# A change to a kernel

A Trainium2 kernel in raw Bass. Each change is traced through the code before it is run; then its result is given, and at the end why.

## The inputs

From the reference program:

~~~python
D_MODEL = 1024
BATCH = 1
SEQ = 1024
DEPTH = 1
GLA_HEADS = 4
GLA_DK = 64
GLA_DV = 128
GLA_KEY_W = GLA_HEADS * GLA_DK
GLA_VAL_W = GLA_HEADS * GLA_DV
GLA_GATE_RANK = 16
GLA_GATE_NORMALIZER = 16.0
GLA_CHUNK = 64
POOL_GROUPS = 4
POOL_WINDOWS = (2, 4, 8, 16)
POOL_W = D_MODEL // 2
POOL_GW = POOL_W // POOL_GROUPS
IN_WIDTHS = (GLA_KEY_W, GLA_KEY_W, GLA_VAL_W, GLA_VAL_W, GLA_GATE_RANK, POOL_W, D_MODEL, D_MODEL)
D_IN = sum(IN_WIDTHS)
N_GROUPS = 4
EXPERTS_PER_GROUP = 8
N_EXPERTS = N_GROUPS * EXPERTS_PER_GROUP
TOP_K_IN_GROUP = 2
D_EXPERT = 256
MOE_BLOCK = 128
NORM_EPS = 1e-6
MIX_WIDTH = D_MODEL
CONV_WIDTH = MIX_WIDTH // 2
ATTN_HEADS = 8
HEAD_DIM = (MIX_WIDTH - CONV_WIDTH) // ATTN_HEADS
ATTN_WIDTH = ATTN_HEADS * HEAD_DIM
CONV_K = 3
DILATED_CONFIGS = ((128, 1), (512, 4), (2048, 16))
Q_BLOCK = 128
NUM_BUCKETS = 32
MAX_DISTANCE = 1024
EPS = 1e-6
NEG = -1e30
_drawn_inputs = setup_inputs
def setup_inputs(seed=0):
    out = dict(first_inputs(seed))
    for name, value in second_inputs(seed + 1).items():
        if name != "x":
            out[name + "_2"] = value
    return out
def setup_inputs(seed=0):
    import zlib
    import numpy as np
    out = dict(_drawn_inputs(seed))
    spreads = {}
    factors = {'b_router_group': 7.763,
     'b_router_expert': 3.416,
     'conv_b_2': 8.0,
     'q_norm_w_2': 8.0,
     'k_norm_w_2': 8.0,
     'rel_bias_2': 3.091}
    for name, (base, spread) in spreads.items():
        noise = np.random.default_rng([zlib.crc32(name.encode()), seed]).standard_normal(out[name].shape)
        drawn = base * np.exp(spread * noise) if base else spread * noise
        out[name] = __import__('jax').numpy.asarray(drawn.astype(out[name].dtype))
    for name, factor in factors.items():
        out[name] = (out[name] * factor).astype(out[name].dtype)
    return out
~~~

## The kernel

This version passes the check below. Parts that the changes do not touch are left out, as marked.

~~~python
import numpy as np
import concourse.bass as bass
from concourse import mybir
F32 = mybir.dt.float32
F32R = mybir.dt.float32r
BF16 = mybir.dt.bfloat16
I32 = mybir.dt.int32
U32 = mybir.dt.uint32
ALU = mybir.AluOpType
ACTF = mybir.ActivationFunctionType
AX_X = mybir.AxisListType.X
P = 128
T = 1024
D = 1024
NT = T // P
KC = D // P
EPS = 1e-6
NEG = -1e30
NE = 32
NOV = 15
ROWS = (NE + NOV) * P
NGA = 384
NGB = 512
KB = 1024
# ... lines 25 to 47 left out
    def bucket(rel):
        n = np.abs(rel)
        nf = np.maximum(n, 1).astype(np.float32)
        large = 8 + (np.log(nf / np.float32(8)) / np.float32(np.log(1024 / 8)) * np.float32(8)).astype(np.int32)
        return np.where(rel > 0, 16, 0) + np.where(n < 8, n, np.minimum(large, 15))
    da = np.arange(NGA) - 191
    m = np.arange(NGB) - 255
    mult = np.concatenate([(np.abs(da) <= 64).astype(int), (np.abs(m) <= 64).astype(int) + (m % 4 == 0)])
# ... lines 56 to 62 left out
class Sem:
    def __init__(self, nc, name):
        self.s = nc.alloc_semaphore(name)
        self.n = 0
class Build:
    def __init__(self, nc):
        self.nc = nc
        self.pe, self.act, self.dve, self.pool, self.sp = nc.tensor, nc.scalar, nc.vector, nc.gpsimd, nc.sync
        self.engines = [self.pe, self.act, self.dve, self.pool, self.sp]
        self.sem = {k: Sem(nc, "s_" + k) for k in ("pe", "act", "dve", "pool")}
        self.memo = {}
        self.dsem = {}
        self.base = (nc.sbuf_base + 31) // 32 * 32
        self.psum = nc.alloc_psum_tensor("ps", [P, 8, 512], F32)
        self.free = [[] for _ in range(8)]
        self.nbank = 0
    def sb(self, name, shape, dt, off):
        return self.nc.alloc_sbuf_tensor_at(name, shape, dt, offset=self.base + off)
    def wait(self, eng, *toks):
        for t in toks:
            if t is None:
                continue
            if isinstance(t, list):
                self.wait(eng, *t)
                continue
            s, v = t
            key = (id(eng), id(s))
            if self.memo.get(key, 0) < v:
                eng.wait_ge(s.s, v)
                self.memo[key] = v
    def inc(self, ins, s, d=1):
        ins.then_inc(s.s, d)
        s.n += d
        return (s, s.n)
    def P(self, ins):
        return self.inc(ins, self.sem["pe"])
    def A(self, ins):
        return self.inc(ins, self.sem["act"])
    def V(self, ins):
        return self.inc(ins, self.sem["dve"])
    def G(self, ins):
        return self.inc(ins, self.sem["pool"])
    def dma(self, eng, slot, out, in_, **kw):
        if slot not in self.dsem:
            self.dsem[slot] = Sem(self.nc, "d_" + slot)
        return self.inc(eng.dma_start(out, in_, **kw), self.dsem[slot], 16)
    def banks(self, n):
        if self.nbank % 8 + n > 8:
            self.nbank += 8 - self.nbank % 8
        b = self.nbank % 8
        self.nbank += n
        for j in range(b, b + n):
            self.wait(self.pe, self.free[j])
            self.free[j] = []
        return b
    def release(self, b, n, *toks):
        for j in range(b, b + n):
            self.free[j] = self.free[j] + list(toks)
    def barrier(self, engines=None):
        toks = [(s, s.n) for s in self.sem.values() if s.n]
        for e in engines or self.engines:
            self.wait(e, toks)
def fa(ap, dims):
    return bass.AP(ap.tensor, ap.offset, [list(ap.ap[0])] + [list(d) for d in dims])
class Stream:
    def __init__(self, b, name, tiles, raw, hi, lo, guard=()):
        self.b, self.tiles, self.name = b, tiles, name
        self.raw = [b.sb(f"{name}_raw{i}", [P, 8, 256], F32, o) for i, o in enumerate(raw)]
        self.hi = [b.sb(f"{name}_hi{i}", [P, 8, 256], F32R, o) for i, o in enumerate(hi)]
        self.lo = [b.sb(f"{name}_lo{i}", [P, 8, 256], F32R, o) for i, o in enumerate(lo)]
        self.guard = list(guard)
        self.loaded, self.split_tok, self.used = {}, {}, {}
        self.nl = self.ns = 0
    def load(self):
        i = self.nl
        if i >= len(self.tiles):
            return
        self.nl += 1
        b, n = self.b, len(self.raw)
        b.wait(b.sp, self.guard if i == 0 else None, self.split_tok.get(i - n))
        toks = []
        for j, (k0, k1, c0, c1, src) in enumerate(self.tiles[i]):
            toks.append(b.dma(b.sp, f"{self.name}{i % n}_{j}", self.raw[i % n][:, k0:k1, c0:c1], src))
        self.loaded[i] = toks
    def split(self):
        i = self.ns
        if i >= len(self.tiles):
            return
        self.ns += 1
        b, n, m = self.b, len(self.raw), len(self.hi)
        kk = max(t[1] for t in self.tiles[i])
        cc = max(t[3] for t in self.tiles[i])
        raw, hi, lo = self.raw[i % n][:, 0:kk, 0:cc], self.hi[i % m][:, 0:kk, 0:cc], self.lo[i % m][:, 0:kk, 0:cc]
        b.wait(b.act, self.loaded[i], self.used.get(i - m))
        ta = b.A(b.act.activation(hi, raw, ACTF.Copy))
        b.wait(b.dve, self.loaded[i], self.used.get(i - m), ta)
        tv = b.V(b.dve.tensor_tensor(lo, raw, hi, ALU.subtract))
        self.split_tok[i] = [ta, tv]
    def ahead(self, i):
        while self.ns < min(i + 2, len(self.tiles)):
            self.split()
            self.load()
    def parts(self, i):
        m = len(self.hi)
        return self.hi[i % m], self.lo[i % m]
def col_tile(w, c0, width=256):
    src = w[:, c0:c0 + width].rearrange("(k p) n -> p k n", p=P)
    return [(0, src.shape[1], 0, width, src)]
def build(nc, a, out, meta):
    at = meta
    b = Build(nc)
    pe, act, dve, pool, sp = b.pe, b.act, b.dve, b.pool, b.sp
    ps = b.psum
    wait = b.wait
# ... lines 177 to 193 left out
    stat = b.sb("stat", [P, 96], F32, o)
    o += 384
    assert o <= 15 * KB
    def cs(name):
        n, w = at[name]
        return cst[:, n:n + w]
    ident = cs("ident")
# ... lines 201 to 215 left out
    def dram(name, shape, dt=F32):
        return nc.dram_tensor(name, shape, dt).ap()
    sgd = dram("sgd", [2 * D, T])
    h2d = dram("h2d", [T, D])
# ... lines 220 to 225 left out
    ycd = dram("ycd", [2, 512, T])
    def rstd_chain(ss, n, scale):
        wait(dve, (b.sem["act"], b.sem["act"].n), (b.sem["dve"], b.sem["dve"].n))
        t = b.V(dve.tensor_scalar(ss, ss, scale, EPS, ALU.mult, ALU.add))
        wait(dve, t)
        t = b.V(dve.reciprocal(ss, ss))
        wait(act, t)
        return b.A(act.activation(ss, ss, ACTF.Sqrt))
# ... lines 234 to 246 left out
    tiles = [col_tile(w_in, 1552), col_tile(w_in, 1808), col_tile(w_in, 1536, 128), col_tile(w_in, 0), col_tile(w_in, 256),
             col_tile(w_in, 512), col_tile(w_in, 768), col_tile(w_in, 1024), col_tile(w_in, 1280)]
    tiles += [col_tile(w_in, 2064 + 256 * i) for i in range(8)]
    for i in range(4):
        tiles.append([(0, 4, 0, 256, a["w_gla_branch"][:, 256 * i:256 * i + 256].rearrange("(k p) n -> p k n", p=P)),
                      (4, 8, 0, 256, a["w_pool_branch"][:, 256 * i:256 * i + 256].rearrange("(k p) n -> p k n", p=P))])
    tiles += [col_tile(a["w_out"], 256 * i) for i in range(4)]
    st = Stream(b, "wA", tiles, [79 * KB, 87 * KB], [95 * KB, 111 * KB], [103 * KB, 119 * KB])
    t_x = [b.dma(sp, f"x{i}", xt[i][:], a["x"][i * P:(i + 1) * P, :]) for i in range(2)]
    st.load()
# ... lines 257 to 263 left out
    for j in range(NOV):
        t_yz = b.dma(pool, "yz", yd[(NE + j) * P:(NE + j + 1) * P, :], zt[:])
    def split_evac(src, hi, lo, *toks):
        wait(act, *toks)
        ta = b.A(act.activation(hi, src, ACTF.Copy))
        wait(dve, *toks, ta)
        tv = b.V(dve.tensor_tensor(lo, src, hi, ALU.subtract))
        return ta, tv
    tsq = []
    for i in range(NT):
        wait(act, t_x[i], tsq[i - 2] if i >= 2 else None)
        s2 = xs[i % 2]
        tsq.append(b.A(act.activation(s2[:], xt[i][:], ACTF.Square, accum_out=stat[:, i:i + 1])))
        if i % 4 == 3:
            t_r = rstd_chain(stat[:, i - 3:i + 1], 4, 1.0 / D)
            wait(dve, t_r, t_g1)
    wait(dve, t_r)
    t_up = []
    wait(dve, t_c)
# ... lines 283 to 289 left out
        bk = b.banks(2)
# ... lines 291 to 295 left out
        src = ps[:, bk:bk + 2, :].rearrange("p b (k t) -> p (b k) t", t=P)
        ta, tv = split_evac(src, hhi[:, :, i * P:(i + 1) * P], hlo[:, :, i * P:(i + 1) * P], t)
# ... lines 298 to 302 left out
    def mm3_channels(W, c0, H, kk, k0=0, koff=0):
        bk = b.banks(2)
        (whi, wlo), (xhi, xlo) = W, H
        for k in range(kk):
            for j, (w, x) in enumerate(((whi, xhi), (whi, xlo), (wlo, xhi))):
                for half in range(2):
                    last = pe.matmul(ps[:, bk + half, :], w[:, k0 + k, c0:c0 + P],
                                     x[:, koff + k, half * 512:(half + 1) * 512],
                                     start=(k == 0 and j == 0), stop=(k == kk - 1 and j == 2))
        return bk, b.P(last)
    def mm3_tokens(W, lhs):
        bk = b.banks(1)
        for k in range(KC):
            for j, (x, w) in enumerate(((0, 0), (0, 1), (1, 0))):
                last = pe.matmul(ps[:, bk, 0:256], lhs(x, k), W[w][:, k, :],
                                 start=(k == 0 and j == 0), stop=(k == KC - 1 and j == 2))
        return bk, b.P(last)
    H1 = (hhi, hlo)
    def wait_parts(i):
        wait(pe, st.split_tok[i])
    n = 0
    t_uT, t_q, t_k, t_v, t_rg = [], [], [], [], []
    for tt in range(2):
# ... lines 326 to 333 left out
        st.used[n] = t
# ... lines 335 to 337 left out
    bk, t = mm3_channels(st.parts(n), 0, H1, KC)
    st.used[n] = t
# ... lines 340 to 345 left out
    for dst, toks in ((qT, t_q), (kT, t_k)):
# ... lines 347 to 354 left out
        st.used[n] = t
# ... lines 356 to 374 left out
        st.used[n] = t
# ... lines 376 to 389 left out
        st.used[n] = t
# ... lines 391 to 409 left out
        last = pe.matmul(ps[:, zb + i // 2, (i % 2) * 256:(i % 2) * 256 + 256], alow[0:17, i * P:(i + 1) * P], wa[0:17, :],
                         start=True, stop=True)
# ... lines 412 to 422 left out
    t2 = b.V(dve.tensor_scalar(gf, z, 0.0, None, ALU.min))
# ... lines 424 to 472 left out
        def inc_at(c, hp):
            col = ((c - 4 * c4) // 2) * 256 + hp * P
            return ib + c % 2, col
# ... lines 476 to 517 left out
        def o_(h, lo=0, hi=P):
            return ps[lo:hi, ob + h % 2, (h // 2) * P:(h // 2 + 1) * P]
# ... lines 520 to 543 left out
    def gla_turn(i, t):
        tb = b.banks(1)
        wait(pe, t)
        for h in range(4):
            last = pe.transpose(ps[:, tb, h * P:(h + 1) * P], osc[i % 2][:, h * P:(h + 1) * P], ident)
        t = b.P(last)
        os_free[i % 2] = t
        ta, tv = split_evac(ps[:, tb, :].rearrange("p (h t) -> p h t", h=4), ohi[:, :, i * P:(i + 1) * P],
                            olo[:, :, i * P:(i + 1) * P], t)
        b.release(tb, 1, ta, tv)
        t_oT.extend([ta, tv])
# ... lines 555 to 591 left out
        bk = b.banks(2)
        wait(pe, t)
        for half in range(2):
# ... lines 595 to 597 left out
        src = ps[:, bk:bk + 2, :].rearrange("p b t -> p (b t)")
        wait(act, t)
        ta = b.A(act.activation(mhi[:, g, :], src, ACTF.Copy, scale=vecs[:, g:g + 1]))
        wait(dve, t, ta)
        tv = b.V(dve.scalar_tensor_tensor(mlo[:, g, :], src, vecs[:, g:g + 1], mhi[:, g, :], ALU.mult, ALU.subtract))
        b.release(bk, 2, ta, tv)
        t_mix += [ta, tv]
    ghi = b.sb("ghi", [P, KC, T], F32R, 127 * KB)
    glo = b.sb("glo", [P, KC, T], F32R, 159 * KB)
    sg = [[b.sb(f"sg{s}{i}", [P, T], F32, 191 * KB + (2 * s + i) * 4 * KB) for i in range(2)] for s in range(2)]
    b.barrier((act, dve, sp))
    t_sgl, sgfree = {}, {}
    def sg_load(m):
        for s in range(2):
            wait(sp, sgfree.get(m - 2), t_sg[m + 8 * s])
            t_sgl[m, s] = b.dma(sp, f"sgl{s}{m % 2}", sg[s][m % 2][:], sgd[(m + 8 * s) * P:(m + 8 * s + 1) * P, :])
    wait(sp, t_sg)
    sg_load(0)
    sg_load(1)
    wait(pe, t_oT, t_mix)
    t_g = []
    for tt in range(4):
        st.ahead(n)
        wait_parts(n)
        for mm in range(2):
            m = 2 * tt + mm
            by, t1 = mm3_channels(st.parts(n), mm * P, (ohi, olo), 4)
# ... lines 625 to 639 left out
        st.used[n] = t2
        n += 1
    t_P2 = t2
    x1 = b.sb("x1", [P, NT, D], F32, 15 * KB)
    wait(sp, t_P2)
    t_xr = b.dma(sp, "xr", x1[:], a["x"].rearrange("(i p) d -> p i d", p=P))
    wait(pe, t_g)
    t_x1 = [[] for _ in range(NT)]
    for tt in range(4):
        st.ahead(n)
        wait_parts(n)
        for i in range(NT):
            bk, t = mm3_tokens(st.parts(n), lambda x, k: (ghi, glo)[x][:, k, i * P:(i + 1) * P])
            wait(dve, t, t_xr)
            dst = x1[:, i, tt * 256:tt * 256 + 256]
            t2 = b.V(dve.tensor_tensor(dst, dst, ps[:, bk, 0:256], ALU.add))
            b.release(bk, 1, t2)
            t_x1[i].append(t2)
        st.used[n] = t
        n += 1
    t_P3 = t
    h2 = [b.sb(f"h2{i}", [P, D], F32, 47 * KB + i * 4 * KB) for i in range(2)]
    h2T = [b.sb(f"h2T{i}", [P, KC, P], F32, 55 * KB + i * 4 * KB) for i in range(2)]
    g2b = b.sb("g2b", [P, D], F32, 63 * KB)
    wr = b.sb("wr", [P, KC, 36], F32, 67 * KB)
    brb = b.sb("brb", [P, 36], F32, 68 * KB + 512)
    ro = 69 * KB
    def rt(name, shape, dt=F32):
        nonlocal ro
        nb = 4
        for s in shape[1:]:
            nb *= s
        nb = (nb + 31) // 32 * 32
        if ro < 79 * KB < ro + nb:
            ro = 201 * KB
        x = b.sb(name, shape, dt, ro)
        ro += nb
        assert ro <= 207 * KB
        return x
    pers = 199 * KB
    dsti = b.sb("dsti", [P, NT, 2], I32, pers)
    wgt = b.sb("wgt", [P, NT, 2], F32, pers + 64)
    rowi = b.sb("rowi", [P, NE + NOV], I32, pers + 128)
    rowt = b.sb("rowt", [NE + NOV, P], F32, pers + 384)
    ovi = b.sb("ovi", [1, 32], I32, pers + 1024)
    NW = 5
    ew = [[b.sb(f"ew{j}_{s}", [P, 8, 256] if s < 2 else [P, 2, D], F32, 79 * KB + j * 24 * KB + s * 8 * KB) for s in range(3)]
          for j in range(NW)]
    ew_free, t_ew = {}, {}
    def e_load(e, j):
        wait(sp, ew_free.get(j))
        src = [a["w_exp_gate"], a["w_exp_up"], a["w_exp_down"]]
        toks = []
        for s in range(3):
            w = src[s][e] if isinstance(e, int) else src[s][bass.ds(e, 1), :, :].rearrange("o d n -> (o d) n")
            toks.append(b.dma(sp, f"{b.tag}ew{j}_{s}", ew[j][s][:], w.rearrange("(p k) n -> p k n", p=P)))
        return toks
    b.tag = ""
    wait(sp, t_P3, t_P2)
    t_wr = [b.dma(sp, "wr", wr[:], a["w_router"].rearrange("(k p) n -> p k n", p=P)),
            b.dma(sp, "brb", brb[:], a["b_router"].partition_broadcast(P)),
            b.dma(sp, "g2b", g2b[:], a["norm2_g"].partition_broadcast(P))]
    for e in range(NW):
        t_ew[e] = e_load(e, e)
    for e in (act, dve, pool, sp):
        wait(e, t_P3, t_yz, t_tab0)
    for i in range(NT):
        wait(act, t_x1[i], (b.sem["act"], b.sem["act"].n - 1))
        b.A(act.activation(h2[i % 2][:], x1[:, i, :], ACTF.Square, accum_out=stat[:, 48 + i:49 + i]))
    t_r = rstd_chain(stat[:, 48:56], 8, 1.0 / D)
    lb = b.banks(1)
    lg = ps[:, lb, :].rearrange("p (i n) -> p i n", i=NT)
    wait(dve, t_r, t_wr)
    h2free, hTfree = [None, None], [None, None]
    t_h2d = []
    for i in range(NT):
        wait(dve, h2free[i % 2])
        t = b.V(dve.scalar_tensor_tensor(h2[i % 2][:], x1[:, i, :], stat[:, 48 + i:49 + i], g2b[:], ALU.mult, ALU.mult))
        wait(pool, t)
        td = b.dma(pool, f"h2d{i % 2}", h2d[i * P:(i + 1) * P, :], h2[i % 2][:])
        t_h2d.append(td)
        bk = 1 + 2 * (i % 3) + lb if False else None
        bk = b.banks(2)
        if bk <= lb < bk + 2:
            bk = b.banks(2)
        wait(pe, t)
        for k in range(KC):
            last = pe.transpose(ps[:, bk + k // 4, (k % 4) * P:(k % 4 + 1) * P], h2[i % 2][:, k * P:(k + 1) * P], ident)
        t = b.P(last)
        h2free[i % 2] = [t, td]
        wait(act, t, hTfree[i % 2])
        ta = b.A(act.activation(h2T[i % 2][:], ps[:, bk:bk + 2, :].rearrange("p b (k t) -> p (b k) t", t=P), ACTF.Copy))
        b.release(bk, 2, ta)
        wait(pe, ta, t_wr)
        for k in range(KC):
            last = pe.matmul(lg[:, i, 0:36], h2T[i % 2][:, k, :], wr[:, k, :], start=(k == 0), stop=(k == KC - 1))
        hTfree[i % 2] = t_lg = b.P(last)
    L = rt("L", [P, NT, 36])
    G8 = rt("G8", [P, NT, 8])
    M8 = rt("M8", [P, NT, 8])
# ... lines 740 to 763 left out
    def V(ins):
        t = b.V(ins)
        wait(dve, t)
        return t
    wait(dve, t_lg, t_wr)
    V(dve.tensor_tensor(L[:], lg[:, :, 0:36], fa(brb[:], [(0, NT), (1, 36)]), ALU.add))
    b.release(lb, 1, (b.sem["dve"], b.sem["dve"].n))
    V(dve.memset(G8[:], -3.0e38))
    V(dve.tensor_copy(G8[:, :, 0:4], L[:, :, 0:4]))
    for i in range(NT):
        V(dve.max(M8[:, i, :], G8[:, i, :]))
# ... lines 775 to 840 left out
    t_dst = V(dve.tensor_copy(dsti[:], r12[:].rearrange("p j i -> p i j")))
# ... lines 842 to 845 left out
    V(dve.tensor_scalar(bf[:, 0:16], bf[:, 0:16], float(NE - 1), None, ALU.min))
    V(dve.tensor_copy(ovi[:, 0:16], bf[:, 0:16]))
    t_ov = V(dve.tensor_copy(ovi[:, 16:17], i1[:, 31:32]))
    wait(pool, t_dst, t_tab0, t_c)
    tokc = cs("tok")
    t_sc = []
    for i in range(NT):
        for j in range(2):
# ... lines 854 to 857 left out
            t_sc.append(b.inc(ins, b.dsem[sl], 16))
    wait(sp, t_sc)
    t_rt = b.dma(sp, "rowt", rowt[:], tab.rearrange("(b p) n -> b (p n)", p=P))
    wait(pe, t_rt)
# ... lines 862 to 864 left out
    t_row = b.V(dve.tensor_copy(rowi[:], ps[:, tb, 0:NE + NOV]))
    b.release(tb, 1, t_row)
    xg = [b.sb(f"xg{i}", [P, D], F32, 47 * KB + i * 4 * KB) for i in range(3)]
    xT = [b.sb(f"xT{i}", [P, KC, P], F32, 59 * KB + i * 4 * KB) for i in range(2)]
    ya = [b.sb(f"ya{i}", [P, D], F32, 67 * KB + i * 4 * KB) for i in range(2)]
    sgm = [b.sb(f"sgm{i}", [P, 256], F32, 75 * KB + i * KB) for i in range(2)]
    aT = [b.sb(f"aT{i}", [P, 2, P], F32, 77 * KB + i * KB) for i in range(2)]
    nreg = nc.values_load
    b.barrier((pe, act, dve, pool, sp))
    t_f = {k: None for k in ("xg0", "xg1", "xg2", "xT0", "xT1", "ya0", "ya1", "sgm0", "sgm1", "aT0", "aT1",
                             "bx", "bg0", "bg1", "ba", "bd")}
    t_xg, t_xT, t_act, t_aT = {}, {}, {}, {}
    def e_gather(nb, row):
        s = nb % 3
        wait(pool, t_f[f"xg{s}"], t_row, t_h2d)
        ins = pool.indirect_dma_start(xg[s][:], None, h2d, bass.IndirectOffsetOnAxis(rowi[:, row:row + 1], 0))
        key = f"{b.tag}xg{s}"
        if key not in b.dsem:
            b.dsem[key] = Sem(nc, "d_" + key)
        t_xg[nb] = b.inc(ins, b.dsem[key], 16)
    def e_turn(nb):
        s = nb % 3
        wait(pe, t_xg[nb], t_f["bx"])
        v = xg[s][:].rearrange("p (d k) -> p k d", k=KC)
        for k in range(KC):
            last = pe.transpose(ps[:, k // 4, (k % 4) * P:(k % 4 + 1) * P], v[:, k, :], ident)
        t = b.P(last)
        t_f[f"xg{s}"] = t
        q = nb % 2
        wait(act, t, t_f[f"xT{q}"])
        wait(dve, t, t_f[f"xT{q}"])
        ta = b.A(act.activation(xT[q][:, 0:4, :], ps[:, 0, :].rearrange("p (k t) -> p k t", t=P), ACTF.Copy))
        tv = b.V(dve.tensor_copy(xT[q][:, 4:8, :], ps[:, 1, :].rearrange("p (k t) -> p k t", t=P)))
        t_f["bx"] = [ta, tv]
        t_xT[nb] = [ta, tv]
    def e_up(nb, j, tw):
        q = nb % 2
        wait(pe, t_xT[nb], tw, t_f[f"bg{q}"])
        for s in range(2):
            for k in range(KC):
                last = pe.matmul(ps[:, 2 + q, s * 256:s * 256 + 256], xT[q][:, k, :], ew[j][s][:, k, :],
                                 start=(k == 0), stop=(k == KC - 1))
        t = b.P(last)
        t_f[f"xT{q}"] = t
        wait(act, t, t_f[f"sgm{q}"])
        ta = b.A(act.activation(sgm[q][:], ps[:, 2 + q, 0:256], ACTF.Silu))
        wait(dve, ta)
        tv = b.V(dve.tensor_tensor(sgm[q][:], sgm[q][:], ps[:, 2 + q, 256:512], ALU.mult))
        t_f[f"bg{q}"] = tv
        t_act[nb] = tv
    def e_act(nb):
        q = nb % 2
        wait(pe, t_act[nb], t_f["ba"])
        v = sgm[q][:].rearrange("p (f j) -> p j f", j=2)
        for j in range(2):
            last = pe.transpose(ps[:, 4, j * P:(j + 1) * P], v[:, j, :], ident)
        t = b.P(last)
        t_f[f"sgm{q}"] = t
        wait(dve, t, t_f[f"aT{q}"])
        t_aT[nb] = t_f["ba"] = b.V(dve.tensor_copy(aT[q][:].rearrange("p j t -> p (j t)"), ps[:, 4, 0:256]))
    def e_down(nb, j, tw, row0):
        q = nb % 2
        wait(pe, t_aT[nb], t_f["bd"])
        for half in range(2):
            for f in range(2):
                last = pe.matmul(ps[:, 5 + half, :], aT[q][:, f, :], ew[j][2][:, f, half * 512:half * 512 + 512],
                                 start=(f == 0), stop=(f == 1))
        t = b.P(last)
        t_f[f"aT{q}"] = t
        ew_free[j] = t
        wait(act, t, t_f[f"ya{q}"])
        wait(dve, t, t_f[f"ya{q}"])
        ta = b.A(act.activation(ya[q][:, 0:512], ps[:, 5, :], ACTF.Copy))
        tv = b.V(dve.tensor_copy(ya[q][:, 512:1024], ps[:, 6, :]))
        t_f["bd"] = [ta, tv]
        wait(pool, ta, tv)
        t_f[f"ya{q}"] = b.dma(pool, f"{b.tag}ya{q}", yd[row0:row0 + P, :], ya[q][:])
    e_gather(0, 0)
    e_gather(1, 1)
    e_turn(0)
    e_up(0, 0, t_ew[0])
    e_turn(1)
    for e in range(NE):
        if e + 2 < NE:
            e_gather(e + 2, e + 2)
        e_act(e)
        if e + 1 < NE:
            e_up(e + 1, (e + 1) % NW, t_ew[e + 1])
        if e + 2 < NE:
            e_turn(e + 2)
        e_down(e, e % NW, t_ew[e], e * P)
        if e + NW < NE:
            t_ew[e + NW] = e_load(e + NW, e % NW)
    t_y = [t_f["ya0"], t_f["ya1"]]
    b.barrier()
    for e in b.engines:
        wait(e, t_y, t_ov)
    nov = nc.values_load(ovi[0:1, 16:17], min_val=0, max_val=NOV)
    main_sem, main_memo = b.sem, dict(b.memo)
    b.sem = {k: Sem(nc, "o_" + k) for k in main_sem}
    b.tag = "o"
    for j in range(NOV):
        with nc.If(nov > j):
            for k in t_f:
                t_f[k] = None
            ew_free.clear()
            ereg = nc.values_load(ovi[0:1, j:j + 1], engines=(sp.engine,), min_val=0, max_val=NE - 1)
            tw = e_load(ereg, 0)
            e_gather(0, NE + j)
            e_turn(0)
            e_up(0, 0, tw)
            e_act(0)
            e_down(0, 0, tw, (NE + j) * P)
            b.barrier()
            for e in b.engines:
                wait(e, t_f["ya0"])
        nc.end_all_ifs()
    b.sem, b.memo, b.tag = main_sem, main_memo, ""
# ... lines 983 to 997 left out
    st = Stream(b, "wB", tl2, [143 * KB, 151 * KB], [159 * KB, 175 * KB], [167 * KB, 183 * KB])
# ... lines 999 to 1001 left out
    def y_gather(i):
        for j in range(2):
            wait(pool, yfree.get(i - 2), t_dst)
            ins = pool.indirect_dma_start(yg[j][i % 2][:], None, yd, bass.IndirectOffsetOnAxis(dsti[:, i, j:j + 1], 0))
            key = f"yg{j}{i % 2}"
            if key not in b.dsem:
                b.dsem[key] = Sem(nc, "d_" + key)
            t_yg[i, j] = b.inc(ins, b.dsem[key], 16)
# ... lines 1010 to 1013 left out
    for i in range(NT):
# ... lines 1015 to 1018 left out
        yfree[i] = t
        wait(act, t, (b.sem["act"], b.sem["act"].n - 1))
        b.A(act.activation(hs[i % 2][:], x1[:, i, :], ACTF.Square, accum_out=stat[:, 64 + i:65 + i]))
        if i + 2 < NT:
# ... lines 1023 to 1025 left out
    t_r = rstd_chain(stat[:, 64:72], 8, 1.0 / D)
    wait(dve, t_r, t_gf)
    for i in range(NT):
        t = b.V(dve.scalar_tensor_tensor(x1[:, i, :], x1[:, i, :], stat[:, 64 + i:65 + i], gfb[:], ALU.mult, ALU.mult))
        wait(act, t, (b.sem["act"], b.sem["act"].n - 1))
        b.A(act.activation(hs[i % 2][:], x1[:, i, :], ACTF.Square, accum_out=stat[:, 72 + i:73 + i]))
        wait(pool, t)
        t_x3.append(b.dma(pool, f"x3{i}", x3d[i * P:(i + 1) * P, :], x1[:, i, :]))
    t_r = rstd_chain(stat[:, 72:80], 8, 1.0 / D)
    wait(dve, t_r)
    for i in range(NT):
        wait(dve, hsfree[i % 2])
        t = b.V(dve.scalar_tensor_tensor(hs[i % 2][:], x1[:, i, :], stat[:, 72 + i:73 + i], gnb[:], ALU.mult, ALU.mult))
        bk = b.banks(2)
# ... lines 1040 to 1044 left out
        src = ps[:, bk:bk + 2, :].rearrange("p b (k t) -> p (b k) t", t=P)
        ta, tv = split_evac(src, khi[:, :, i * P:(i + 1) * P], klo[:, :, i * P:(i + 1) * P], t)
# ... lines 1047 to 1053 left out
    bk = b.banks(2)
# ... lines 1055 to 1089 left out
        bc, t2 = mm3_channels(st.parts(n), P, H2, KC)
        st.used[n] = t2
# ... lines 1092 to 1100 left out
        bg, t1 = mm3_channels(st.parts(n), 0, H2, KC)
# ... lines 1102 to 1104 left out
        bz, t2 = mm3_channels(st.parts(n), P, H2, KC)
        st.used[n] = t2
# ... lines 1107 to 1113 left out
        ta, tv = split_evac(cz[:], yh[:], yl[:], t)
# ... lines 1115 to 1119 left out
        for tt in range(2):
# ... lines 1121 to 1173 left out
        st.used[n] = t
# ... lines 1175 to 1181 left out
    PT = [b.sb(f"PT{i}", [P, 512], F32, 57 * KB + i * 2 * KB) for i in range(4)]
# ... lines 1183 to 1216 left out
    def z_load(blk):
        wait(sp, zfree.get(blk - 2))
        t_zr[blk] = b.dma(sp, f"zr{blk % 2}", zr[blk % 2][:],
                            bass.AP(zd.tensor, blk * P * 512, [[512, 4], [2048, 32], [1, 512]]))
# ... lines 1221 to 1235 left out
        tv = b.V(dve.tensor_tensor_reduce(Sb[sl][:].rearrange("p (a x) -> p a x", a=2),
                                          ps[:, s, :].rearrange("p (a x) -> p a x", a=2),
                                          fa(tb_[:, h, off:off + 256], [(stride, 2), (1, 256)]), -1.0, 3.0e38, ALU.add, ALU.min,
                                          nm[:, u:u + 1]))
# ... lines 1240 to 1292 left out
        src = ps[:, 7, :].rearrange("p (c r j) -> p c r j", c=4, r=4)
        hi = ath[:, :, blk * P:(blk + 1) * P].rearrange("p c (j r) -> p c r j", r=4)
        lo = atl[:, :, blk * P:(blk + 1) * P].rearrange("p c (j r) -> p c r j", r=4)
# ... lines 1296 to 1301 left out
        toks = [ta, tv]
# ... lines 1303 to 1308 left out
    st = Stream(b, "wC", [col_tile(w3, 256 * i) for i in range(4)], [175 * KB, 183 * KB], [79 * KB, 95 * KB], [87 * KB, 103 * KB])
    NU = len(units)
# ... lines 1311 to 1333 left out
    for tt in range(4):
# ... lines 1335 to 1337 left out
            def lhs(x, k):
                s = slice(i * P, (i + 1) * P)
                return yc[:, x, k, s] if k < 4 else (ath, atl)[x][:, k - 4, s]
# ... lines 1341 to 1347 left out
        st.used[tt] = t
    wait(pool, ofree)
    wait(sp, ofree)
_W = ["norm1_g", "w_in", "w_alpha_up", "b_alpha", "gla_norm_g", "w_gla_branch", "pool_w", "pool_scale", "w_pool_branch", "w_out",
      "norm2_g", "w_exp_gate", "w_exp_up", "w_exp_down"]
_V = ["norm_f_g"]
_S = ["norm_w_2", "w_in_2", "conv_w_2", "conv_b_2", "q_norm_w_2", "k_norm_w_2", "rel_bias_2", "w_out_2"]
# ... lines 1355 to 1368 left out
def program(nc, at, arr):
    a = {}
    for k, v in arr.items():
        a[k] = nc.dram_tensor("in_" + k, v.shape, mybir.dt.from_np(v.dtype), kind="ExternalInput").ap()
    out = nc.dram_tensor("out_0", [T, D], F32, kind="ExternalOutput").ap()
    build(nc, a, out, at)
def kernel(**inputs):
    import concourse.bacc as bacc
    from concourse.bass_utils import run_bass_kernel_spmd as run
    at, arr = arrays_of({k: np.asarray(v) for k, v in inputs.items()})
    nc = bacc.Bacc("TRN2", target_bir_lowering=False, num_devices=1)
    program(nc, at, arr)
    r = run(nc, [{"in_" + k: v for k, v in arr.items()}], core_ids=[0])
    return r.results[0]["out_0"].reshape(1, T, D)
~~~

## The check

Each version is built for the chip and then run in the instruction-level simulator with its race detector on. The run must end, and the outputs must be finite and agree with the reference within bounds. A version can fail by a data race, a semaphore race, a deadlock, NaN or inf, wrong values, a read of memory that it has not written, or a refusal by the build. The simulator fills memory that was never written with NaN and refuses most reads of bytes that still belong to an earlier tile.

## Change 1, to the kernel above

~~~diff
--- before.py
+++ after.py
@@ -250,7 +250,6 @@
     for i in range(4):
         tiles.append([(0, 4, 0, 256, a["w_gla_branch"][:, 256 * i:256 * i + 256].rearrange("(k p) n -> p k n", p=P)),
                       (4, 8, 0, 256, a["w_pool_branch"][:, 256 * i:256 * i + 256].rearrange("(k p) n -> p k n", p=P))])
-    tiles += [col_tile(a["w_out"], 256 * i) for i in range(4)]
     st = Stream(b, "wA", tiles, [79 * KB, 87 * KB], [95 * KB, 111 * KB], [103 * KB, 119 * KB])
     t_x = [b.dma(sp, f"x{i}", xt[i][:], a["x"][i * P:(i + 1) * P, :]) for i in range(2)]
     st.load()
@@ -616,8 +615,16 @@
     sg_load(1)
     wait(pe, t_oT, t_mix)
     t_g = []
+    wo = Stream(b, "wO", [col_tile(a["w_out"], 256 * i) for i in range(4)], [87 * KB, 79 * KB],
+                [111 * KB, 95 * KB, 47 * KB, 63 * KB], [119 * KB, 103 * KB, 55 * KB, 71 * KB])
     for tt in range(4):
         st.ahead(n)
+        if tt == 3:
+            wo.split_tok.update({-2: st.split_tok[n - 1], -1: st.split_tok[n]})
+            wo.used[-4] = st.used[n - 1]
+            wo.load()
+            wo.load()
+            wo.split()
         wait_parts(n)
         for mm in range(2):
             m = 2 * tt + mm
@@ -640,100 +647,113 @@
         st.used[n] = t2
         n += 1
     t_P2 = t2
+    wo.used.update({-3: t_P2, -2: t_P2, -1: t_P2})
     x1 = b.sb("x1", [P, NT, D], F32, 15 * KB)
+    h2 = [b.sb(f"h2{i}", [P, D], F32, 79 * KB + i * 4 * KB) for i in range(2)]
+    h2T = [b.sb(f"h2T{i}", [P, KC, P], F32, 87 * KB + i * 4 * KB) for i in range(2)]
+    g2b = b.sb("g2b", [P, D], F32, 201 * KB)
+    wr = b.sb("wr", [P, KC, 36], F32, 205 * KB)
+    pers = 10 * KB
+    dsti = b.sb("dsti", [P, NT, 2], I32, pers)
+    wgt = b.sb("wgt", [P, NT, 2], F32, pers + 64)
+    rowi = b.sb("rowi", [P, NE + NOV], I32, pers + 128)
+    rowt = b.sb("rowt", [NE + NOV, P], F32, pers + 384)
+    ovi = b.sb("ovi", [1, 32], I32, pers + 1024)
+    brb = b.sb("brb", [P, 36], F32, pers + 1280)
     wait(sp, t_P2)
-    t_xr = b.dma(sp, "xr", x1[:], a["x"].rearrange("(i p) d -> p i d", p=P))
+    t_xr = [b.dma(sp, f"xr{i}", x1[:, i, :], a["x"][i * P:(i + 1) * P, :]) for i in range(NT)]
+    wo.split()
+    wo.load()
+    wo.split()
+    wo.load()
+    wo.split()
+    wait(sp, sgfree[6], sgfree[7])
+    t_wr = [b.dma(sp, "wr", wr[:], a["w_router"].rearrange("(k p) n -> p k n", p=P)),
+            b.dma(sp, "brb", brb[:], a["b_router"].partition_broadcast(P)),
+            b.dma(sp, "g2b", g2b[:], a["norm2_g"].partition_broadcast(P))]
+    t_wo = wo.split_tok[3]
     wait(pe, t_g)
-    t_x1 = [[] for _ in range(NT)]
-    for tt in range(4):
-        st.ahead(n)
-        wait_parts(n)
-        for i in range(NT):
-            bk, t = mm3_tokens(st.parts(n), lambda x, k: (ghi, glo)[x][:, k, i * P:(i + 1) * P])
-            wait(dve, t, t_xr)
-            dst = x1[:, i, tt * 256:tt * 256 + 256]
-            t2 = b.V(dve.tensor_tensor(dst, dst, ps[:, bk, 0:256], ALU.add))
-            b.release(bk, 1, t2)
-            t_x1[i].append(t2)
-        st.used[n] = t
-        n += 1
-    t_P3 = t
-    h2 = [b.sb(f"h2{i}", [P, D], F32, 47 * KB + i * 4 * KB) for i in range(2)]
-    h2T = [b.sb(f"h2T{i}", [P, KC, P], F32, 55 * KB + i * 4 * KB) for i in range(2)]
-    g2b = b.sb("g2b", [P, D], F32, 63 * KB)
-    wr = b.sb("wr", [P, KC, 36], F32, 67 * KB)
-    brb = b.sb("brb", [P, 36], F32, 68 * KB + 512)
-    ro = 69 * KB
+    t_x1 = {}
+    def out_proj(i, tt):
+        wait(pe, wo.split_tok[tt])
+        bk, t = mm3_tokens(wo.parts(tt), lambda x, k: (ghi, glo)[x][:, k, i * P:(i + 1) * P])
+        wait(dve, t, t_xr[i])
+        dst = x1[:, i, tt * 256:tt * 256 + 256]
+        t_x1[i, tt] = b.V(dve.tensor_tensor(dst, dst, ps[:, bk, 0:256], ALU.add))
+        b.release(bk, 1, t_x1[i, tt])
+        return t
+    lb = b.banks(1)
+    lg = ps[:, lb, :].rearrange("p (i n) -> p i n", i=NT)
+    h2free, hTfree = [None, None], [None, None]
+    t_h2d, t_h2 = [], {}
+    def h2_norm(i):
+        wait(act, [t_x1[i, tt] for tt in range(4)], t_wo, h2free[i % 2])
+        b.A(act.activation(h2[i % 2][:], x1[:, i, :], ACTF.Square, accum_out=stat[:, 48 + i:49 + i]))
+        t = rstd_chain(stat[:, 48 + i:49 + i], 1, 1.0 / D)
+        wait(dve, t, t_wr)
+        t_h2[i] = b.V(dve.scalar_tensor_tensor(h2[i % 2][:], x1[:, i, :], stat[:, 48 + i:49 + i], g2b[:], ALU.mult, ALU.mult))
+        wait(pool, t_h2[i])
+        t_h2d.append(b.dma(pool, f"h2d{i % 2}", h2d[i * P:(i + 1) * P, :], h2[i % 2][:]))
+    def h2_turn(i):
+        bk = b.banks(2)
+        if bk <= lb < bk + 2:
+            bk = b.banks(2)
+        wait(pe, t_h2[i])
+        for k in range(KC):
+            last = pe.transpose(ps[:, bk + k // 4, (k % 4) * P:(k % 4 + 1) * P], h2[i % 2][:, k * P:(k + 1) * P], ident)
+        t = b.P(last)
+        h2free[i % 2] = [t, t_h2d[i]]
+        wait(act, t, hTfree[i % 2])
+        ta = b.A(act.activation(h2T[i % 2][:], ps[:, bk:bk + 2, :].rearrange("p b (k t) -> p (b k) t", t=P), ACTF.Copy))
+        b.release(bk, 2, ta)
+        return ta
+    def h2_logits(i, ta):
+        wait(pe, ta, t_wr)
+        for k in range(KC):
+            last = pe.matmul(lg[:, i, 0:36], h2T[i % 2][:, k, :], wr[:, k, :], start=(k == 0), stop=(k == KC - 1))
+        hTfree[i % 2] = b.P(last)
+    for i in range(NT):
+        out_proj(i, 0)
+    turned = {}
+    for i in range(NT + 2):
+        if 0 <= i - 1 < NT:
+            turned[i - 1] = h2_turn(i - 1)
+        if i < NT:
+            for tt in range(1, 4):
+                t_P3 = out_proj(i, tt)
+            h2_norm(i)
+        if 0 <= i - 1 < NT:
+            h2_logits(i - 1, turned[i - 1])
+    t_lg = hTfree[(NT - 1) % 2]
+    worder = [("g", 0), ("u", 0), ("g", 1), ("u", 1)]
+    for e in range(NE):
+        if e + 2 < NE:
+            worder += [("g", e + 2), ("u", e + 2)]
+        worder.append(("d", e))
+    wat = {x: i for i, x in enumerate(worder)}
+    wsrc = {"g": a["w_exp_gate"], "u": a["w_exp_up"], "d": a["w_exp_down"]}
+    def w_view(kind, w):
+        if kind == "d":
+            return w.rearrange("(p j) (q n) -> p (j q) n", j=2, n=256)
+        return w.rearrange("(p k) n -> p k n", p=P)
+    ew = Stream(b, "wE", [[(0, 8, 0, 256, w_view(k, wsrc[k][e]))] for k, e in worder], [(169 + 8 * i) * KB for i in range(4)],
+                [(105 + 16 * i) * KB for i in range(4)] + [89 * KB], [(113 + 16 * i) * KB for i in range(4)] + [97 * KB])
+    ew.guard = [t_P3]
+    ew.used.update({i - 5: t_P3 for i in range(5)})
+    for _ in range(4):
+        ew.load()
+    ro = 47 * KB
     def rt(name, shape, dt=F32):
         nonlocal ro
         nb = 4
         for s in shape[1:]:
             nb *= s
-        nb = (nb + 31) // 32 * 32
-        if ro < 79 * KB < ro + nb:
-            ro = 201 * KB
         x = b.sb(name, shape, dt, ro)
-        ro += nb
-        assert ro <= 207 * KB
+        ro += (nb + 31) // 32 * 32
+        assert ro <= 79 * KB
         return x
-    pers = 199 * KB
-    dsti = b.sb("dsti", [P, NT, 2], I32, pers)
-    wgt = b.sb("wgt", [P, NT, 2], F32, pers + 64)
-    rowi = b.sb("rowi", [P, NE + NOV], I32, pers + 128)
-    rowt = b.sb("rowt", [NE + NOV, P], F32, pers + 384)
-    ovi = b.sb("ovi", [1, 32], I32, pers + 1024)
-    NW = 5
-    ew = [[b.sb(f"ew{j}_{s}", [P, 8, 256] if s < 2 else [P, 2, D], F32, 79 * KB + j * 24 * KB + s * 8 * KB) for s in range(3)]
-          for j in range(NW)]
-    ew_free, t_ew = {}, {}
-    def e_load(e, j):
-        wait(sp, ew_free.get(j))
-        src = [a["w_exp_gate"], a["w_exp_up"], a["w_exp_down"]]
-        toks = []
-        for s in range(3):
-            w = src[s][e] if isinstance(e, int) else src[s][bass.ds(e, 1), :, :].rearrange("o d n -> (o d) n")
-            toks.append(b.dma(sp, f"{b.tag}ew{j}_{s}", ew[j][s][:], w.rearrange("(p k) n -> p k n", p=P)))
-        return toks
-    b.tag = ""
-    wait(sp, t_P3, t_P2)
-    t_wr = [b.dma(sp, "wr", wr[:], a["w_router"].rearrange("(k p) n -> p k n", p=P)),
-            b.dma(sp, "brb", brb[:], a["b_router"].partition_broadcast(P)),
-            b.dma(sp, "g2b", g2b[:], a["norm2_g"].partition_broadcast(P))]
-    for e in range(NW):
-        t_ew[e] = e_load(e, e)
-    for e in (act, dve, pool, sp):
+    for e in (act, dve, pool):
         wait(e, t_P3, t_yz, t_tab0)
-    for i in range(NT):
-        wait(act, t_x1[i], (b.sem["act"], b.sem["act"].n - 1))
-        b.A(act.activation(h2[i % 2][:], x1[:, i, :], ACTF.Square, accum_out=stat[:, 48 + i:49 + i]))
-    t_r = rstd_chain(stat[:, 48:56], 8, 1.0 / D)
-    lb = b.banks(1)
-    lg = ps[:, lb, :].rearrange("p (i n) -> p i n", i=NT)
-    wait(dve, t_r, t_wr)
-    h2free, hTfree = [None, None], [None, None]
-    t_h2d = []
-    for i in range(NT):
-        wait(dve, h2free[i % 2])
-        t = b.V(dve.scalar_tensor_tensor(h2[i % 2][:], x1[:, i, :], stat[:, 48 + i:49 + i], g2b[:], ALU.mult, ALU.mult))
-        wait(pool, t)
-        td = b.dma(pool, f"h2d{i % 2}", h2d[i * P:(i + 1) * P, :], h2[i % 2][:])
-        t_h2d.append(td)
-        bk = 1 + 2 * (i % 3) + lb if False else None
-        bk = b.banks(2)
-        if bk <= lb < bk + 2:
-            bk = b.banks(2)
-        wait(pe, t)
-        for k in range(KC):
-            last = pe.transpose(ps[:, bk + k // 4, (k % 4) * P:(k % 4 + 1) * P], h2[i % 2][:, k * P:(k + 1) * P], ident)
-        t = b.P(last)
-        h2free[i % 2] = [t, td]
-        wait(act, t, hTfree[i % 2])
-        ta = b.A(act.activation(h2T[i % 2][:], ps[:, bk:bk + 2, :].rearrange("p b (k t) -> p (b k) t", t=P), ACTF.Copy))
-        b.release(bk, 2, ta)
-        wait(pe, ta, t_wr)
-        for k in range(KC):
-            last = pe.matmul(lg[:, i, 0:36], h2T[i % 2][:, k, :], wr[:, k, :], start=(k == 0), stop=(k == KC - 1))
-        hTfree[i % 2] = t_lg = b.P(last)
     L = rt("L", [P, NT, 36])
     G8 = rt("G8", [P, NT, 8])
     M8 = rt("M8", [P, NT, 8])
@@ -846,6 +866,10 @@
     V(dve.tensor_scalar(bf[:, 0:16], bf[:, 0:16], float(NE - 1), None, ALU.min))
     V(dve.tensor_copy(ovi[:, 0:16], bf[:, 0:16]))
     t_ov = V(dve.tensor_copy(ovi[:, 16:17], i1[:, 31:32]))
+    ew.used[-1] = [t_P3, t_dst]
+    for _ in range(4):
+        ew.split()
+        ew.load()
     wait(pool, t_dst, t_tab0, t_c)
     tokc = cs("tok")
     t_sc = []
@@ -865,15 +889,17 @@
     t_row = b.V(dve.tensor_copy(rowi[:], ps[:, tb, 0:NE + NOV]))
     b.release(tb, 1, t_row)
     xg = [b.sb(f"xg{i}", [P, D], F32, 47 * KB + i * 4 * KB) for i in range(3)]
-    xT = [b.sb(f"xT{i}", [P, KC, P], F32, 59 * KB + i * 4 * KB) for i in range(2)]
-    ya = [b.sb(f"ya{i}", [P, D], F32, 67 * KB + i * 4 * KB) for i in range(2)]
-    sgm = [b.sb(f"sgm{i}", [P, 256], F32, 75 * KB + i * KB) for i in range(2)]
-    aT = [b.sb(f"aT{i}", [P, 2, P], F32, 77 * KB + i * KB) for i in range(2)]
-    nreg = nc.values_load
-    b.barrier((pe, act, dve, pool, sp))
+    xT = [[b.sb(f"xT{x}{i}", [P, KC, P], F32R, 59 * KB + (2 * i + x) * 4 * KB) for x in range(2)] for i in range(2)]
+    ya = [b.sb(f"ya{i}", [P, D], F32, 75 * KB + i * 4 * KB) for i in range(2)]
+    sgm = [b.sb(f"sgm{i}", [P, 256], F32, 83 * KB + i * KB) for i in range(2)]
+    aT = [[b.sb(f"aT{x}{i}", [P, 2, P], F32R, 85 * KB + (2 * i + x) * KB) for x in range(2)] for i in range(2)]
+    for e in (act, dve, pool, sp):
+        wait(e, t_row, t_lg, t_ov)
+    wait(pool, t_sc)
     t_f = {k: None for k in ("xg0", "xg1", "xg2", "xT0", "xT1", "ya0", "ya1", "sgm0", "sgm1", "aT0", "aT1",
                              "bx", "bg0", "bg1", "ba", "bd")}
-    t_xg, t_xT, t_act, t_aT = {}, {}, {}, {}
+    t_xg, t_xT, t_up2, t_act, t_aT = {}, {}, {}, {}, {}
+    TERMS = ((0, 0), (0, 1), (1, 0))
     def e_gather(nb, row):
         s = nb % 3
         wait(pool, t_f[f"xg{s}"], t_row, t_h2d)
@@ -883,35 +909,34 @@
             b.dsem[key] = Sem(nc, "d_" + key)
         t_xg[nb] = b.inc(ins, b.dsem[key], 16)
     def e_turn(nb):
-        s = nb % 3
+        s, q = nb % 3, nb % 2
         wait(pe, t_xg[nb], t_f["bx"])
         v = xg[s][:].rearrange("p (d k) -> p k d", k=KC)
         for k in range(KC):
             last = pe.transpose(ps[:, k // 4, (k % 4) * P:(k % 4 + 1) * P], v[:, k, :], ident)
         t = b.P(last)
         t_f[f"xg{s}"] = t
+        wait(act, t_f[f"xT{q}"])
+        src = ps[:, 0:2, :].rearrange("p b (k t) -> p (b k) t", t=P)
+        t_xT[nb] = t_f["bx"] = list(split_evac(src, xT[q][0][:], xT[q][1][:], t))
+    def e_up(nb, parts, toks, done):
         q = nb % 2
-        wait(act, t, t_f[f"xT{q}"])
-        wait(dve, t, t_f[f"xT{q}"])
-        ta = b.A(act.activation(xT[q][:, 0:4, :], ps[:, 0, :].rearrange("p (k t) -> p k t", t=P), ACTF.Copy))
-        tv = b.V(dve.tensor_copy(xT[q][:, 4:8, :], ps[:, 1, :].rearrange("p (k t) -> p k t", t=P)))
-        t_f["bx"] = [ta, tv]
-        t_xT[nb] = [ta, tv]
-    def e_up(nb, j, tw):
+        wait(pe, t_xT[nb], t_f[f"bg{q}"])
+        for s in range(2):
+            wait(pe, toks[s])
+            for k in range(KC):
+                for j, (x, w) in enumerate(TERMS):
+                    last = pe.matmul(ps[:, 2 + q, s * 256:s * 256 + 256], xT[q][x][:, k, :], parts[s][w][:, k, :],
+                                     start=(k == 0 and j == 0), stop=(k == KC - 1 and j == 2))
+            t = b.P(last)
+            done(s, t)
+        t_f[f"xT{q}"] = t_up2[nb] = t
+    def e_gate(nb):
         q = nb % 2
-        wait(pe, t_xT[nb], tw, t_f[f"bg{q}"])
-        for s in range(2):
-            for k in range(KC):
-                last = pe.matmul(ps[:, 2 + q, s * 256:s * 256 + 256], xT[q][:, k, :], ew[j][s][:, k, :],
-                                 start=(k == 0), stop=(k == KC - 1))
-        t = b.P(last)
-        t_f[f"xT{q}"] = t
-        wait(act, t, t_f[f"sgm{q}"])
+        wait(act, t_up2[nb], t_f[f"sgm{q}"])
         ta = b.A(act.activation(sgm[q][:], ps[:, 2 + q, 0:256], ACTF.Silu))
         wait(dve, ta)
-        tv = b.V(dve.tensor_tensor(sgm[q][:], sgm[q][:], ps[:, 2 + q, 256:512], ALU.mult))
-        t_f[f"bg{q}"] = tv
-        t_act[nb] = tv
+        t_act[nb] = t_f[f"bg{q}"] = b.V(dve.tensor_tensor(sgm[q][:], sgm[q][:], ps[:, 2 + q, 256:512], ALU.mult))
     def e_act(nb):
         q = nb % 2
         wait(pe, t_act[nb], t_f["ba"])
@@ -920,18 +945,19 @@
             last = pe.transpose(ps[:, 4, j * P:(j + 1) * P], v[:, j, :], ident)
         t = b.P(last)
         t_f[f"sgm{q}"] = t
-        wait(dve, t, t_f[f"aT{q}"])
-        t_aT[nb] = t_f["ba"] = b.V(dve.tensor_copy(aT[q][:].rearrange("p j t -> p (j t)"), ps[:, 4, 0:256]))
-    def e_down(nb, j, tw, row0):
+        wait(act, t_f[f"aT{q}"])
+        t_aT[nb] = t_f["ba"] = list(split_evac(ps[:, 4, 0:256].rearrange("p (j t) -> p j t", j=2), aT[q][0][:], aT[q][1][:], t))
+    def e_down(nb, parts, tok, row0):
         q = nb % 2
-        wait(pe, t_aT[nb], t_f["bd"])
+        wait(pe, t_aT[nb], t_f["bd"], tok)
+        wv = [x[:].rearrange("p (j h q) n -> p j h (q n)", j=2, h=2) for x in parts]
         for half in range(2):
             for f in range(2):
-                last = pe.matmul(ps[:, 5 + half, :], aT[q][:, f, :], ew[j][2][:, f, half * 512:half * 512 + 512],
-                                 start=(f == 0), stop=(f == 1))
+                for j, (x, w) in enumerate(TERMS):
+                    last = pe.matmul(ps[:, 5 + half, :], aT[q][x][:, f, :], wv[w][:, f, half, :],
+                                     start=(f == 0 and j == 0), stop=(f == 1 and j == 2))
         t = b.P(last)
         t_f[f"aT{q}"] = t
-        ew_free[j] = t
         wait(act, t, t_f[f"ya{q}"])
         wait(dve, t, t_f[f"ya{q}"])
         ta = b.A(act.activation(ya[q][:, 0:512], ps[:, 5, :], ACTF.Copy))
@@ -939,22 +965,39 @@
         t_f["bd"] = [ta, tv]
         wait(pool, ta, tv)
         t_f[f"ya{q}"] = b.dma(pool, f"{b.tag}ya{q}", yd[row0:row0 + P, :], ya[q][:])
-    e_gather(0, 0)
-    e_gather(1, 1)
+        return t
+    def main_up(e):
+        ids = [wat["g", e], wat["u", e]]
+        def done(s, t):
+            ew.used[ids[s]] = t
+        e_up(e, [ew.parts(i) for i in ids], [ew.split_tok[i] for i in ids], done)
+    def main_down(e):
+        i = wat["d", e]
+        ew.used[i] = e_down(e, ew.parts(i), ew.split_tok[i], e * P)
+    b.tag = ""
+    for e in range(3):
+        e_gather(e, e)
     e_turn(0)
-    e_up(0, 0, t_ew[0])
     e_turn(1)
-    for e in range(NE):
-        if e + 2 < NE:
-            e_gather(e + 2, e + 2)
-        e_act(e)
+    main_up(0)
+    e_gate(0)
+    for e in range(NE + 1):
         if e + 1 < NE:
-            e_up(e + 1, (e + 1) % NW, t_ew[e + 1])
+            main_up(e + 1)
+        for _ in range(3):
+            if ew.ns < len(worder) and ew.ns - 5 <= (wat["g", e + 1] if e + 1 < NE else len(worder)):
+                ew.split()
+                ew.load()
+        if e + 1 < NE:
+            e_gate(e + 1)
+        if e < NE:
+            e_act(e)
         if e + 2 < NE:
             e_turn(e + 2)
-        e_down(e, e % NW, t_ew[e], e * P)
-        if e + NW < NE:
-            t_ew[e + NW] = e_load(e + NW, e % NW)
+        if e >= 1:
+            main_down(e - 1)
+        if e + 3 < NE:
+            e_gather(e + 3, e + 3)
     t_y = [t_f["ya0"], t_f["ya1"]]
     b.barrier()
     for e in b.engines:
@@ -967,14 +1010,20 @@
         with nc.If(nov > j):
             for k in t_f:
                 t_f[k] = None
-            ew_free.clear()
             ereg = nc.values_load(ovi[0:1, j:j + 1], engines=(sp.engine,), min_val=0, max_val=NE - 1)
-            tw = e_load(ereg, 0)
+            t_ow = []
+            for s, kind in enumerate("gud"):
+                w = wsrc[kind][bass.ds(ereg, 1), :, :].rearrange("o d n -> (o d) n")
+                t_ow.append(b.dma(sp, f"ow{s}", ew.raw[s][:], w_view(kind, w)))
+            for s in range(3):
+                t_ow[s] = list(split_evac(ew.raw[s][:], ew.hi[s][:], ew.lo[s][:], t_ow[s]))
+            parts = [(ew.hi[s], ew.lo[s]) for s in range(3)]
             e_gather(0, NE + j)
             e_turn(0)
-            e_up(0, 0, tw)
+            e_up(0, parts, t_ow, lambda s, t: None)
+            e_gate(0)
             e_act(0)
-            e_down(0, 0, tw, (NE + j) * P)
+            e_down(0, parts[2], t_ow[2], (NE + j) * P)
             b.barrier()
             for e in b.engines:
                 wait(e, t_f["ya0"])
~~~

### Trace

1. Hunks in order.
 - The four `w_out` tiles leave stream `wA`.
 - Stream `wO` is added: raw at 87/79 KB, four hi/lo pairs at 111/119, 95/103, 47/55, 63/71. It is primed inside `tt == 3`.
 - `h2`, `h2T`, `g2b`, `wr`, `pers` and `brb` move, and `xr` becomes eight DMAs.
 - The output projection becomes `out_proj(i, tt)`, interleaved with `h2_norm`, `h2_turn` and `h2_logits`; `lb` is taken before all of them.
 - Expert weights become stream `wE`: four raws, five hi/lo pairs, order `worder`.
 - `rt` starts at 47 KB.
 - `xT` and `aT` become hi/lo pairs, and a barrier becomes explicit waits.
 - `e_up` splits into `e_up` and `e_gate`, and the main expert loop is reordered.
 - The overflow branch loads into `ew.raw[0..2]` and splits there.

2. Does `wO` take over the `wA` buffers safely? `wA` now holds 9 + 8 + 4 = 21 tiles, so at `tt == 3` n is 20. Tile 19 used raw 87 and hi/lo 111/119; tile 20 uses raw 79 and hi/lo 95/103. `wo.load()` 0 writes 87 and waits `split_tok[-2]`, which is tile 19's. Load 1 writes 79 and waits tile 20's, which `ahead` has already issued. `wo.split()` 0 writes 111/119 and waits `used[-4]` = `st.used[19]`. Splits 1, 2 and 3 wait `t_P2`. Load 2 (raw 87) follows `split_tok[0]`, and load 3 (raw 79) follows `split_tok[1]`. The handover closes.

3. Do `h2` (79 to 87 KB) and `h2T` (87 to 95 KB) collide with the `wO` raws? `h2_norm` does `wait(act, ..., t_wo, ...)` with `t_wo = wo.split_tok[3]`, both the ACT and the DVE token. The last raw readers are splits 2 and 3, and the tokens of 3 are later counts on the same queues. DVE writes `h2` after the ACT square, through `rstd_chain`. Closed.

4. Do `g2b` at 201 and `wr` at 205 KB overlap the `sg` tiles at 199 to 207 KB? `wait(sp, sgfree[6], sgfree[7])` precedes their loads. The lines that set `sgfree` are left out, but `sg_load` uses the same tokens for reuse. The room at `pers` = 10 KB depends on the left-out constants layout and is not judged.

5. Is the `h2` double buffer ordered? `h2_norm(2)` waits `h2free[0]`, set by `h2_turn(0)` in trip 1 as the transpose token and the `h2d` DMA token. The DVE overwrite follows through ACT. The buffer closes.

6. Who owns bank `lb`? The lines are `lb = b.banks(1)`, then `lg = ps[:, lb, :]...`. `banks` only rotates: `b = self.nbank % 8`, then waits on `self.free[j]` and clears it. It has no notion of a bank that is still held. Removed code ran every `mm3_tokens` before taking `lb`. Afterwards it took only pairs, with `if bk <= lb < bk + 2: bk = b.banks(2)` to step over it. In the new code `h2_turn` keeps that test, but `out_proj` calls `mm3_tokens`, whose line is plain `bk = b.banks(1)`. Can it return `lb`?

7. Run by hand with `lb` = 0, so nbank is 1 mod 8.
 - `out_proj(0..7, 0)`: banks 1, 2, 3, 4, 5, 6, 7, 0. The eighth is `lb`; it holds no logits yet. nbank is 1 mod 8.
 - Trip 0: `out_proj(0, 1..3)` takes 1, 2, 3; then `h2_norm(0)`.
 - Trip 1: `h2_turn(0)` takes 4 and 5; `out_proj(1, 1..3)` takes 6, 7 and 0. `out_proj(1, 3)` is in `lb`, columns 0 to 255. Then `h2_logits(0)` writes `lg[:, 0, 0:36]`, columns 0 to 35 of `lb`.
 - Trip 2: turn 1, 2; projections 3, 4, 5; logits of tile 1 at columns 64 to 99.
 - Trip 3: turn 6, 7; projections 0, 1, 2. `out_proj(3, 1)` overwrites columns 0 to 255 of `lb`, where the logits of tiles 0 and 1 lie.

8. Does this hang on the unknown start of `lb`? From `lb` = L, the eight first projections end on L; then 3 + 2 + 3 = 8 more banks end on L again. A pair skips a bank only if it would start at 7, so that the turn of trip 1 starts at L+4 = 7, L = 3: nbank goes to 0, the pair is 0, 1 and the projections are 2, 3, 4, so `lb` = 3 is hit one projection earlier. For L = 2 the turn is 6, 7 and the projections 0, 1, 2. For L = 4 they are 2, 3, 4; for L = 6, 4, 5, 6; for L = 7, 5, 6, 7. Every start puts a projection of trip 1 into `lb` just before the first logits.

9. Is `h2_logits(0)` on PE ordered after DVE's read of that projection? The reader is `dve.tensor_tensor(dst, dst, ps[:, bk, 0:256], ALU.add)`. Its token goes to `b.release(bk, 1, t_x1[i, tt])`, which on PE only a later `banks` call on that bank waits for. `h2_logits(0)` calls no `banks`; it does `wait(pe, ta, t_wr)`. `ta` is the ACT copy of transpose 0, issued before `h2_norm(1)`, and ACT there had waited only on that transpose and `hTfree`. `t_wr` is three DMAs. PE's last DVE wait that reaches far is `t_h2[0]`, earlier than DVE's adds of trip 1. Bank waits of those projections cover older reads. So nothing orders the DVE read of columns 0 to 35 against the PE write of the same columns, issued straight behind the projection. The Trainium skill's PSUM page says that two engines on one bank and quadrant at once collide even at different columns, and that the hardware does not stall. This is an unordered access pair.

10. Could that pair be saved by PE queue order? PE order places the logits after the projection matmul only; the add runs on another engine and waits for that matmul. The race stands.

11. Remaining places, briefly. `wE` raws at 169 to 201 KB wait `t_P3` by guard on the first load, and later first-use loads follow on the same queue. Its fifth pair, 89/97 KB, overlaps `h2T` and waits `[t_P3, t_dst]`, after the logits were read. The `"d"` view merges `(j q)` with strides 1024 and 256, which combine into one step of 256, and `wv` reads rows 2p + j, matching the `"p (f j) -> p j f"` transpose of `sgm`. F32R operands stand on both sides of the new matmuls. In the overflow branch, `split_evac` tokens are waited by PE in `e_up` and `e_down`. No earlier fault appears.

12. Weighing: the bank of the router logits is handed out again to `out_proj`. Its first effect is a PE write of logits against a pending DVE read in one PSUM bank, in trip 1, on every start of the rotation. The overwritten logits from trip 3 on would give wrong routing, but they come later and a race detector meets the unordered pair first. The forecast is a data race.

Verdict before the run: it fails with a data race (chance of passing: 3 in 100).

### Result

The version failed with a data race.

~~~text
PsumBankConflict: PSUM bank conflict (core 0): DVE READ(ps) and the earlier PE WRITE(ps) both use PSUM bank 2, partitions 0-31, and nothing orders them: the earlier instruction is PE instruction #3026 and engine DVE is only synchronized with PE instructions through #3024.
Prior Instruction I-4520 :  PE Matmult out=[dt.float32@ps_set+1024:[[4096, 128], [1, 36]]] in=[dt.float32@wr_4040_set+36:[[288, 128], [1, 36]], dt.float32@h2T0_4037_set+128:[[1024, 128], [1, 128]]] start_tensor_calc=False stop_tensor_calc=False tile_size=(128, 128) tile_position=(0, 0) 
Current Instruction I-4499 : DVE TensorTensor wait:S[s_pe]>=131 out=[dt.float32@x1_4034_set+1792:[[8192, 128], [1, 256]]] in=[dt.float32@x1_4034_set+1792:[[8192, 128], [1, 256]], dt.float32@ps_set+1024:[[4096, 128], [1, 256]]] op=AluOpType.add  update:S[s_dve]++1
~~~

## Trying a fix

Step 9 found this pair: PE instruction I-4520 writes `lg[:, 0, 0:36]` in bank 2, so `lb` is 2, and DVE instruction I-4499 is the add of `out_proj(1, 3)` at `x1` offset 1792. The repair must keep `out_proj` out of `lb`.

~~~diff
--- before.py
+++ after.py
@@ -677,4 +677,6 @@
     def out_proj(i, tt):
         wait(pe, wo.split_tok[tt])
+        if b.nbank % 8 == lb:
+            b.banks(1)
         bk, t = mm3_tokens(wo.parts(tt), lambda x, k: (ghi, glo)[x][:, k, i * P:(i + 1) * P])
         wait(dve, t, t_xr[i])
~~~

A single-bank request starts at `b.nbank % 8`, so the test steps over `lb` exactly when it would be handed out, and `h2_turn` already steps over it with pairs. The logits then keep their bank until the `L` read. The seven other banks still wait for their releases, and no wait on a later instruction is added. The remaining risk is a second fault hidden so far: the left-out constants around `pers` at 10 KB, or the reordered expert loop. Chance of passing: 75 in 100.

The patched version passed the check.

The run confirms that the patched version passes the check, the `pers` placement and the reordered expert loop included; it was not run on a chip. The patch cures the fault: no projection can be given `lb`, at any start of the rotation. The added `b.banks(1)` brings no wait, since `free[lb]` is empty until the logits are read. Only one bank of the rotation is passed over; the interleaving stays.

## Why change 1 failed

The rule that decides the case comes from the PSUM page of the Trainium skill: accesses of two engines to one bank and quadrant need an order, even at different columns. Before the change, every `mm3_tokens` call of this output projection ran before `lb` was taken, and the pairs drawn afterwards stepped over it.

A chip would be harmed: the page gives an error and mostly wrong data for colliding reads. Later projections in `lb` would also overwrite logits by PE program order (not run).

The trace in hindsight. The forecast of the trace was right. Steps 6 to 9 decided it, and they hold. Step 8 had to leave the start of `lb` open because it depends on left-out lines, and it closed this by trying the starts; the message fits its case L = 2. Step 4 left the room at `pers` open for the same kind of reason; the patched version keeps that placement and passes. The overwritten logits of steps 7 and 12 are gone in the patched version, since `out_proj` now steps over the held bank.

To carry over. When work that draws PSUM banks from a rotating allocator is moved between taking a long-lived bank and its last read, run the rotation by hand and check that every caller, not only the one with a special skip, avoids the held bank.
